# A change to a kernel

A Trainium2 kernel in Tile for eight cores. Each change is traced through the code before it is run; then its result is given, and at the end why.

## The inputs

From the reference program:

~~~python
D_MODEL = 2048
BATCH = 1
SEQ = 256
DEPTH = 1
D_MIX = D_MODEL
A_WIDTH = D_MIX // 2
A_HEADS = 8
A_HEAD_DIM = A_WIDTH // A_HEADS
IDX_HEADS = 16
IDX_DIM = 64
TOPK_MAX = 256
Q_BLOCK = 64
B_WIDTH = D_MIX - A_WIDTH
B_HEADS = 4
B_KEY_WIDTH = B_WIDTH // 2
B_DK = B_KEY_WIDTH // B_HEADS
B_DV = B_WIDTH // B_HEADS
GATE_RANK = 16
GATE_TEMP = 16.0
CHUNK = 64
NUM_BUCKETS = 32
MAX_DISTANCE = 128
EPS = 1e-6
IN_WIDTHS = (A_WIDTH, A_WIDTH, A_WIDTH, A_WIDTH,
             IDX_HEADS * IDX_DIM, IDX_DIM, IDX_HEADS,
             B_KEY_WIDTH, B_KEY_WIDTH, B_WIDTH, B_WIDTH,
             GATE_RANK)
IN_COLS = sum(IN_WIDTHS)
kernel_name = "hymba_dsa_gla_adaln_trunk"
_drawn_inputs = setup_float32
def setup_float32(seed: int = 0) -> dict:
    key = jax.random.key(0)
    ks = jax.random.split(key, 12)
    f32 = jnp.float32
    nrm = lambda k, shape, s: jax.random.normal(k, shape, f32) * s
    return {
        "x": nrm(ks[0], (BATCH, SEQ, D_MODEL), 1.0),
        "c": nrm(ks[1], (BATCH, D_MODEL), 1.0),
        "w_ada": nrm(ks[2], (DEPTH, D_MODEL, 3 * D_MODEL), 0.5 * D_MODEL ** -0.5),
        "b_ada": nrm(ks[3], (DEPTH, 3 * D_MODEL), 0.02),
        "norm_g": 1.0 + nrm(ks[4], (DEPTH, D_MODEL), 0.02),
        "w_in": nrm(ks[5], (DEPTH, D_MODEL, IN_COLS), D_MODEL ** -0.5),
        "w_alpha_up": nrm(ks[6], (DEPTH, GATE_RANK, B_KEY_WIDTH), GATE_RANK ** -0.5),
        "b_alpha": nrm(ks[7], (DEPTH, B_KEY_WIDTH), 0.02),
        "gla_g": 1.0 + nrm(ks[8], (DEPTH, B_DV), 0.02),
        "w_out": nrm(ks[9], (DEPTH, D_MIX, D_MODEL), D_MIX ** -0.5),
        "rel_bias": nrm(ks[10], (NUM_BUCKETS, A_HEADS), 0.5),
        "final_g": 1.0 + nrm(ks[11], (D_MODEL,), 0.02),
    }
def setup_float32(seed=0):
    import zlib
    import numpy as np
    out = dict(_drawn_inputs(seed))
    spreads = {}
    factors = {'b_ada': 3.811,
     'norm_g': 7.565,
     'b_alpha': 30.617,
     'gla_g': 33.376,
     'rel_bias': 3.618,
     'final_g': 8.644}
    for name, (base, spread) in spreads.items():
        noise = np.random.default_rng([zlib.crc32(name.encode()), seed]).standard_normal(out[name].shape)
        drawn = base * np.exp(spread * noise) if base else spread * noise
        out[name] = __import__('jax').numpy.asarray(drawn.astype(out[name].dtype))
    for name, factor in factors.items():
        out[name] = (out[name] * factor).astype(out[name].dtype)
    return out
def setup_inputs():
    return {k: jnp.asarray(v).astype(jnp.bfloat16) for k, v in setup_float32(0).items()}
~~~

## The kernel

This version passes the check below.

~~~python
import math
import numpy as np
from concourse import bass, mybir
from concourse import libnrt as L
BF = mybir.dt.bfloat16
F32 = mybir.dt.float32
SYNC = mybir.DependencyInfo(mybir.DependencyClass.Sync, mybir.DependencyReason.DATA)
ACT = mybir.ActivationFunctionType
OP = mybir.AluOpType
AX = mybir.AxisListType
GROUPS = [list(range(8))]
EIGHT = ("core_a", "core_b", "hbm")
NEG = -(2.0 ** 100)
TAKEN = -(2.0 ** 127)
CLAMP = 16.0 * 80.0
def input_shard_spec():
    return {
        "x": (None, None, EIGHT),
        "norm_g": (None, EIGHT),
        "w_alpha_up": (None, None, ("core_a", "core_b")),
        "b_alpha": (None, ("core_a", "core_b")),
        "gla_g": (None, "hbm"),
        "w_out": (None, None, EIGHT),
        "rel_bias": (None, EIGHT),
        "final_g": (EIGHT,),
    }
def bucket_bounds():
    d = np.arange(256)
    df = np.maximum(d, 1).astype(np.float32)
    large = 16 + (np.log(df / np.float32(16)) / np.float32(math.log(8.0)) * np.float32(16)).astype(np.int32)
    large = np.minimum(large, 31)
    return np.where(d < 16, d, large)
def onehot_table():
    b = bucket_bounds()
    t = np.zeros((33, 384), np.float32)
    for j in range(383):
        d = 255 - j
        if d >= 0:
            t[b[d], j] = 1.0
        else:
            t[32, j] = 1.0
    return t
def selection_table():
    t = np.zeros((128, 32), np.float32)
    for p in range(128):
        t[p, p % 32] = 1.0
    return t
def head_table():
    t = np.zeros((16, 16), np.float32)
    for c in range(4):
        for e in range(2):
            for g in range(2):
                t[4 * (2 * g + c // 2) + 2 * (c % 2) + e, 4 * c + 2 * g + e] = 1.0
    return t
def causal_table():
    t = np.where(np.arange(256)[None, :] <= np.arange(256)[:, None], 0.0, NEG).astype(np.float32)
    return t.reshape(2, 8, 16, 256).transpose(1, 0, 2, 3).reshape(256, 256).astype(mybir.dt.np(BF))
def decay_table():
    tri = np.zeros((128, 128), np.float32)
    for c in (0, 64):
        tri[c:c + 64, c:c + 64] = -np.triu(np.ones((64, 64)))
    mid, last = tri[:, [31, 95]], tri[:, [63, 127]]
    return np.concatenate([tri - np.repeat(mid, 64, axis=1), last - mid, last, mid], axis=1)
def packed_table():
    t = np.zeros((8, 128, 184), np.float32)
    t[:, :, 0:32] = selection_table()
    t[:, :, 32:166] = decay_table()
    t[:, 0:16, 166:182] = head_table()
    t[0::2, :, 182] = 128.0 ** -0.5
    t[1::2, :, 182] = 1.0
    for r in range(8):
        t[r, 2 * (r // 2):2 * (r // 2) + 2, 183] = 1.0 / 256.0
    return t.reshape(1024, 184)
def peer(arm, r):
    phys = L.logical_to_physical_core_id(arm.logical - arm.logical % 8 + r, arm.node_id_4)
    pa = L.PhysicalAddress.from_phys(phys, node_id=arm.node_id_4)
    return dict(pid=pa.pnc, routing_id=pa.rid, dma_engine_mask=L.get_dma_mask_from_physical(arm.pa.phys, phys))
def arrivals(arm, r):
    phys = L.logical_to_physical_core_id(arm.logical - arm.logical % 8 + r, arm.node_id_4)
    return L.get_dma_mask_from_physical(phys, arm.pa.phys).bit_count()
def kernel(tc, ins, outs):
    nc = tc.nc
    with (
        tc.sbuf_pool(name="sb", bufs=1) as sb,
        tc.tile_pool(name="ps", bufs=8, space=bass.MemoryType.PSUM) as ps,
        tc.tile_pool(name="dr", bufs=1, space=bass.MemoryType.DRAM) as dr,
    ):
        body(tc, nc, ins, outs[0], sb, ps, dr)
def body(tc, nc, ins, out, sb, ps, dr):
    pid = nc.sync.partition_id()
    pid_act = nc.scalar.partition_id()
    pid_ve = nc.vector.partition_id()
    par = pid % 2
    pair = pid // 2
    PE, DVE, ACTE, POOL, SP = (nc.tensor, nc.vector, nc.scalar, nc.gpsimd, nc.sync)
    onehot_d = nc.inline_tensor(onehot_table().astype(mybir.dt.np(BF)), name="onehot_tab")
    pack_d = nc.inline_tensor(packed_table(), name="pack_tab")
    causal_d = nc.inline_tensor(causal_table(), name="causal_tab")
    def bank(name):
        return ps.tile([128, 512], F32, name=name, tag="b")
    def bank16(name):
        return ps.tile([128, 1024], BF, name=name, tag="b")
    def tile(name, shape, dt=F32):
        return sb.tile(shape, dt, name=name)
    modc = tile("modc", [128, 4])
    hown = tile("hown", [128, 2, 256], BF)
    hT = [tile(f"hT{b}", [128, 8, 256], BF) for b in range(2)]
    ssx = tile("ssx", [128, 2])
    ssxall = tile("ssxall", [128, 8, 2])
    zst = tile("zst", [128, 8, 2, 2, 16])
    zq8 = tile("zq8", [128, 8, 64])
    ikst = tile("ikst", [128, 32])
    bast = tile("bast", [32, 32], BF)
    ikall = tile("ikall", [128, 8, 2, 16])
    baall = tile("baall", [32, 8, 2, 16], BF)
    zbst = tile("zbst", [128, 2, 256], BF)
    zrx = tile("zrx", [128, 2, 256], BF)
    wsl = tile("wsl", [128, 2, 96], BF)
    sp = tile("sp", [96, 8, 32])
    spall = tile("spall", [96, 8, 32])
    qk = tile("qk", [128, 2, 256], BF)
    vst = tile("vst", [128, 2, 256], BF)
    vv = tile("vv", [128, 2, 2, 128], BF)
    xst = tile("xst", [128, 2, 256], BF)
    qk = tile("qk", [128, 2, 256], BF)
    gg = tile("gg", [128, 2, 256])
    msk = tile("msk", [32, 256], BF)
    mall = tile("mall", [128, 2, 256], BF)
    ssrow = tile("ssrow", [1, 256], BF)
    ssall = tile("ssall", [8, 256], BF)
    mixb = tile("mixb", [128, 256], BF)
    mixball = tile("mixball", [128, 8, 256], BF)
    mixa = tile("mixa", [128, 2, 128], BF)
    mixaall = [tile(f"mixaall{t}", [128, 8, 128], BF) for t in range(2)]
    zall = [tile(f"zall{t}", [128, 8, 256], BF) for t in range(2)]
    zssall = [tile(f"zssall{t}", [128, 8]) for t in range(2)]
    shared = [t[:] for t in (ssxall, *hT, spall, zq8, ikall, baall, zrx, qk, vv, mall, ssall, mixball, *mixaall, *zall, *zssall)]
    E = mybir.EngineType
    with (
        tc.manual_schedule(engines={E.PE, E.DVE, E.Activation, E.Pool, E.SP}),
        tc.collective(replica_groups=GROUPS, shared_outs=shared, sems=20) as cc,
    ):
        (S_XS, S_H0, S_H1, S_WS, S_Z, S_ZB, S_X, S_V, S_M, S_SS, S_MB, S_MA0, S_MA1, S_O0, S_O1, S_Q0, S_Q1, S_IK, S_BA, LOC) = cc.sems
        sent = {r: 0 for r in range(8)}
        LINC = POOL.remote_dma_broadcast_local_sem_inc
        def bcast(dst, src, sem, **pat):
            for r in range(8):
                sent[r] += LINC
            return cc.remote_dma_broadcast_einops(dst, src, remote_sem=sem, local_sem=LOC, **pat)
        def exchange(sem, bufs, sends, wait=True):
            for arm in tc.SwitchCoreId([E.Pool], n=128):
                me = arm.logical % 8
                n = 0
                for r, dst, src in sends(me):
                    to = peer(arm, r)
                    cc.remote_dma(dst, src, remote_sem=sem, local_sem=LOC, **to)
                    n += to["dma_engine_mask"].bit_count()
                if arm.logical < 8:
                    sent[me] += n
                if wait:
                    arrived(arm, sem, bufs, sends)
        def arrived(arm, sem, bufs, sends):
            me = arm.logical % 8
            total = sum(arrivals(arm, s) for s in range(8) for r, _, _ in sends(s) if r == me)
            if total:
                cc.wait_inc(sem, total, acquire=bufs)
        def await_all(sem, bufs, sends):
            for arm in tc.SwitchCoreId([E.Pool], n=128):
                arrived(arm, sem, bufs, sends)
        flow = []
        def paced(inst, depth=5):
            if len(flow) >= depth:
                tc.add_manual_dep(inst.ins, flow[-depth], SYNC, reason="bounded number of loads in flight")
            flow.append(inst.ins.name)
        x_sb = tile("x_sb", [128, 2, 256], BF)
        crow = tile("crow", [16, 128], BF)
        brow = tile("brow", [1, 3, 256], BF)
        gcol = tile("gcol", [128, 2], BF)
        onehot = tile("onehot", [33, 384], BF)
        relb = tile("relb", [32, 1], BF)
        ACTE.dma_start(out=crow[:], in_=ins["c"][0].rearrange("(k p) -> k p", p=128))
        ACTE.dma_start(out=x_sb[:], in_=ins["x"][0].rearrange("(t p) d -> p t d", p=128))
        ACTE.preload_act_table_set("natural_log_exp_and_others")
        w_ada = ins["w_ada"][0].rearrange("(k p) c -> p k c", p=128)
        w_in = ins["w_in"][0].rearrange("(k p) c -> p k c", p=128)
        w_in_b = ins["w_in"][0].rearrange("(r b p) c -> p b r c", b=2, p=128)
        wss = tile("wss", [128, 16, 2, 256], BF)
        for kk in range(0, 16, 4):
            for j in range(2):
                paced(SP.dma_start(out=wss[:, kk:kk + 4, j, :],
                                   in_=w_ada[:, kk:kk + 4, bass.ds(pid * 256 + 2048 * j, 256)]), 5)
            if kk == 0:
                SP.dma_start(out=brow[:], in_=ins["b_ada"].rearrange("o (j c) -> o j c", j=3)[:, :, bass.ds(pid * 256, 256)])
            if kk == 4:
                SP.dma_start(out=gcol[:], in_=ins["norm_g"][0].rearrange("(k p) -> p k", p=128))
        SP.dma_start(out=wsl[:, :, 0:80], in_=w_in[:, bass.ds(pid * 2, 2), 5120:5200])
        SP.dma_start(out=wsl[:, :, 80:96], in_=w_in[:, bass.ds(pid * 2, 2), 8272:8288])
        ones = tile("ones", [128, 128], BF)
        DVE.memset(ones[:], 1.0)
        ones32 = tile("ones32", [128, 128])
        DVE.memset(ones32[:], 1.0)
        eps = tile("eps", [128, 1])
        DVE.memset(eps[:], 1e-6)
        qbias = tile("qbias", [128, 1])
        DVE.memset(qbias[:], -0.5 * math.log(128.0))
        ident = tile("ident", [128, 128], BF)
        POOL.affine_select(out=ident[:], in_=ones[:], pattern=[[-1, 128]], compare_op=OP.is_equal, fill=0.0,
                           base=0, channel_multiplier=1)
        relw = tile("relw", [33, 128], BF)
        POOL.memset(relw[:], NEG)
        walpha = tile("walpha", [33, 128], BF)
        POOL.memset(walpha[0:32], 0.0)
        ident32 = tile("ident32", [128, 128])
        DVE.tensor_copy(out=ident32[:], in_=ident[:])
        sq = tile("sq", [128, 2, 256], BF)
        for t in range(2):
            ACTE.activation(sq[:, t, :], x_sb[:, t, :], ACT.Square, accum_out=ssx[:, t:t + 1])
        cc.wait_inc(S_XS, bcast(ssxall[:], ssx[:], S_XS, repeat="R p f -> S p R f"), acquire=[ssxall[:]])
        for t in range(2):
            POOL.memset(zall[t][:], 0.0)
        wz, wx, wv, wy, wg, wo = (tile(n, [128, 16, 256], BF) for n in ("wz", "wx", "wv", "wy", "wg", "wo"))
        def load(dst, off, ks=(0, 4, 8, 12)):
            for k in ks:
                paced(SP.dma_start(out=dst[:, k:k + 4, :], in_=w_in_b[:, k // 8, k % 8:k % 8 + 4, bass.ds(off, 256)]))
        wz_off = pair * 256 + par * 1104 + 4096
        load(wz, wz_off, (0, 4, 8))
        csig = tile("csig", [16, 128])
        ACTE.activation(csig[:], crow[:], ACT.Exp, scale=-1.0)
        DVE.tensor_scalar(csig[:], csig[:], 1.0, None, OP.add)
        DVE.reciprocal(csig[:], csig[:])
        cact_r = tile("cact_r", [16, 128], BF)
        DVE.tensor_tensor(cact_r[:], csig[:], crow[:], OP.mult)
        pxt = bank16("pxt")
        for t in range(2):
            for b in range(2):
                PE.transpose(pxt[:, 256 * b + 128 * t:256 * b + 128 * (t + 1)], x_sb[:, t, 128 * b:128 * (b + 1)], ident[:])
        pcg = bank16("pcg")
        PE.transpose(pcg[:, 0:16], cact_r[:], ident[0:16, 0:16])
        cT = tile("cT", [128, 16], BF)
        DVE.tensor_copy(out=cT[:], in_=pcg[:, 0:16])
        pmod = bank("pmod")
        warm = bank("warm")
        def mod_cols(ks):
            for k in ks:
                for j in range(2):
                    for h in range(2):
                        c = 2 * j + h
                        PE.matmul(pmod[:, c:c + 1], lhsT=wss[:, k, j, 128 * h:128 * (h + 1)], rhs=cT[:, k:k + 1],
                                  start=(k == 0 and c == 0), stop=(k == 15 and c == 3))
                if k == 3:
                    for j in range(2):
                        for h in range(2):
                            PE.matmul(pmod[:, 2 * j + h:2 * j + h + 1], lhsT=brow[0:1, j, 128 * h:128 * (h + 1)],
                                      rhs=ones[0:1, 0:1], start=False, stop=False)
        def awake(n):
            for w in range(n):
                PE.matmul(warm[:], lhsT=wss[:, w, 0, 0:128], rhs=wss[:, w].rearrange("p a b -> p (a b)"), start=True, stop=True)
        mod_cols(range(0, 8))
        rsx = tile("rsx", [128, 2])
        rdg = tile("rdg", [128, 2, 128])
        rbc = tile("rbc", [128, 256])
        uT = tile("uT", [128, 2, 256])
        DVE.tensor_reduce(rsx[:], ssxall[:].rearrange("p r t -> p t r"), AX.X, OP.add)
        ACTE.activation(rsx[:], rsx[:], ACT.Ln, scale=1.0 / 2048, bias=eps[:, 0:1])
        ACTE.activation(rsx[:], rsx[:], ACT.Exp, scale=-0.5)
        for t in range(2):
            DVE.tensor_scalar(rdg[:, t, :], ident32[:], rsx[:, t:t + 1], None, OP.mult)
        prb = bank("prb")
        PE.matmul(prb[:, 0:256], lhsT=ones32[:], rhs=rdg[:].rearrange("p a b -> p (a b)"), start=True, stop=True)
        DVE.tensor_copy(out=rbc[:], in_=prb[:, 0:256])
        DVE.tensor_tensor(uT[:], pxt[:, 0:512].rearrange("p (b c) -> p b c", b=2),
                          rbc[:].unsqueeze(1).to_broadcast([128, 2, 256]), OP.mult)
        mod_cols(range(8, 12))
        awake(2)
        mod_cols(range(12, 16))
        DVE.scalar_tensor_tensor(out=modc[:, 0:2], in0=pmod[:, 2:4], scalar=1.0, in1=gcol[:], op0=OP.add, op1=OP.mult)
        DVE.tensor_copy(out=modc[:, 2:4], in_=pmod[:, 0:2])
        gates = {}
        def after(inst, gate):
            tc.add_manual_dep(inst.ins, gates[gate].ins.name, SYNC, reason="leave the queues to the exchange")
        DVE.tensor_scalar(hown[:, 0, :], uT[:, 0, :], modc[:, 0:1], modc[:, 2:3], OP.mult, OP.add)
        gates["h"] = ACTE.activation(hown[:, 1, :], uT[:, 1, :], ACT.Identity, bias=modc[:, 3:4], scale=modc[:, 1:2])
        for b in range(2):
            sem = (S_H0, S_H1)[b]
            cc.wait_inc(sem, bcast(hT[b][:], hown[:, b, :], sem, repeat="R p f -> S p R f"), acquire=[hT[b][:]])
        ACTE.dma_start(out=relb[:], in_=ins["rel_bias"][:, :])
        pack = tile("pack", [128, 184])
        causal = tile("causal", [32, 256], BF)
        glag = tile("glag", [128, 1], BF)
        fgb = tile("fgb", [128, 256], BF)
        ACTE.dma_start(out=onehot[:], in_=onehot_d[:, :])
        ACTE.dma_start(out=pack[:], in_=pack_d[bass.ds(pid_act * 128, 128), :])
        ACTE.dma_start(out=causal[:], in_=causal_d[bass.ds(pid_act * 32, 32), :])
        ACTE.dma_start(out=walpha[32:33, :], in_=ins["b_alpha"][:, :])
        ACTE.dma_start(out=glag[:], in_=ins["gla_g"].rearrange("o p -> p o"))
        ACTE.dma_start(out=walpha[16:32, :], in_=ins["w_alpha_up"][0])
        def by_rank(a):
            return a.rearrange("p (t r q) -> p r t q", t=2, r=8)
        awake(6)
        psm = bank("psm")
        for b in range(2):
            PE.matmul(psm[0:96, 0:256], lhsT=wsl[:, b, :], rhs=hown[:, b, :], start=(b == 0), stop=(b == 1))
        gates["s"] = DVE.tensor_copy(out=sp[:].rearrange("p r (t q) -> p r t q", t=2), in_=by_rank(psm[0:96, 0:256]))
        awake(1)
        cc.wait_inc(S_WS, bcast(spall[:], sp[:].rearrange("p r f -> p (r f)"), S_WS, rearrange="R p (S f) -> S p R f"), acquire=[spall[:]])
        POOL.tensor_copy(out=relw[0:32, :], in_=relb[:].to_broadcast([32, 128]))
        smc = tile("smc", [96, 32])
        DVE.tensor_reduce(smc[:], spall[:].rearrange("p r f -> p f r"), AX.X, OP.add)
        iwq = tile("iwq", [16, 32])
        for e in range(2):
            DVE.tensor_copy(out=ikst[64 * e:64 * (e + 1), :], in_=smc[0:64, :])
        DVE.tensor_copy(out=bast[:], in_=smc[64:96, :])
        DVE.tensor_copy(out=iwq[:], in_=smc[64:80, :])
        cc.wait_inc(S_IK, bcast(ikall[:].rearrange("p r t q -> p r (t q)"), ikst[:], S_IK, repeat="R p f -> S p R f"), acquire=[ikall[:]])
        cc.wait_inc(S_BA, bcast(baall[:].rearrange("p r t q -> p r (t q)"), bast[:], S_BA, repeat="R p f -> S p R f"), acquire=[baall[:]])
        sel, ntri, hsel, xscale = pack[:, 0:32], pack[:, 32:166], pack[0:16, 166:182], pack[:, 182:183]
        brep = tile("brep", [128, 384], BF)
        bd = dr.tile([128, 384], BF, name="bd")
        wv_off = pair * 256 + par * 4176 + 2048
        held = SP.dma_start(out=wz[:, 12:16, :], in_=w_in_b[:, 1, 4:8, bass.ds(wz_off, 256)])
        after(held, "h")
        paced(held)
        held = SP.dma_start(out=wv[:, 0:4, :], in_=w_in_b[:, 0, 0:4, bass.ds(wv_off, 256)])
        after(held, "s")
        paced(held)
        load(wv, wv_off, (4,))
        def hk(k):
            return hT[k // 8][:, k % 8, :]
        def columns(ps_of, w, js, ks):
            for k in ks:
                for j in js:
                    p, first, last = ps_of(j)
                    PE.matmul(p, lhsT=w[:, k, 128 * j:128 * (j + 1)], rhs=hk(k),
                              start=(k == 0 and first), stop=(k == 15 and last))
        pz = [bank("pz0"), bank("pz1")]
        z_of = lambda j: (pz[j][:, 0:256], True, True)
        columns(z_of, wz, (0, 1), range(0, 12))
        pb = bank("pb")
        PE.matmul(pb[:, 0:384], lhsT=relw[:], rhs=onehot[:], start=True, stop=True)
        columns(z_of, wz, (0, 1), range(12, 16))
        ACTE.copy(out=zst[:, :, 0], in_=by_rank(pz[0][:, 0:256]))
        gates["z"] = DVE.tensor_copy(out=zst[:, :, 1], in_=by_rank(pz[1][:, 0:256]))
        ACTE.copy(out=zbst[:, 0], in_=pz[0][:, 0:256])
        DVE.tensor_copy(out=zbst[:, 1], in_=pz[1][:, 0:256])
        ACTE.copy(out=brep[:], in_=pb[:, 0:384])
        baT = tile("baT", [33, 2, 8, 16], BF)
        POOL.memset(baT[32:33], 1.0)
        ACTE.copy(out=baT[0:32], in_=baall[:].rearrange("p r t q -> p t r q"))
        def zb_sends(me):
            p, i = me // 2, me % 2
            return [(2 * (2 * (p % 2) + j) + e, zrx[:, p // 2], zbst[:, j])
                    for j in range(2) for e in range(2)] if i == 1 else []
        cc.wait_inc(S_Z, bcast(zq8[:], zst[:].rearrange("p r j t q -> p (r j t q)"), S_Z, rearrange="R p (S f) -> S p R f"),
                    acquire=[zq8[:]])
        exchange(S_ZB, [zrx[:]], zb_sends)
        held = SP.dma_start(out=wv[:, 8:12, :], in_=w_in_b[:, 1, 0:4, bass.ds(wv_off, 256)])
        after(held, "z")
        paced(held)
        load(wv, wv_off, (12,))
        load(wx, pair * 256 + par * 1024)
        pv = bank("pv")
        def v_proj(ks):
            for k in ks:
                for t in range(2):
                    PE.matmul(pv[:, 256 * t:256 * (t + 1)], lhsT=hk(k)[:, 128 * t:128 * (t + 1)], rhs=wv[:, k, :],
                              start=(k == 0 and t == 0), stop=(k == 15 and t == 1))
        v_proj(range(0, 5))
        piw = bank("piw")
        for c in range(4):
            PE.matmul(piw[32 * c:32 * (c + 1), 0:4], lhsT=iwq[:], rhs=hsel[:, 4 * c:4 * (c + 1)],
                      start=True, stop=True)
        v_proj(range(5, 8))
        ppre = bank("ppre")
        for t in range(2):
            s = slice(128 * t, 128 * (t + 1))
            PE.matmul(ppre[:, s], lhsT=baT[:, t].rearrange("p r q -> p (r q)"), rhs=walpha[:], start=(t == 0), stop=(t == 1))
        meanw = tile("meanw", [8, 128], BF)
        zq = tile("zq", [128, 4, 64])
        DVE.tensor_copy(out=zq[:], in_=zq8[:].rearrange("p (a b) f -> p a b f", b=2)[:, :, 0, :])
        iwp = tile("iwp", [128, 4])
        DVE.tensor_copy(out=iwp[:], in_=piw[:, 0:4])
        selw = tile("selw", [128, 32])
        POOL.tensor_copy(out=meanw[:], in_=pack[0:8, 183:184].to_broadcast([8, 128]))
        DVE.tensor_scalar(selw[:], sel, iwp[:, 3:4], None, OP.mult)
        rl = tile("rl", [128, 4, 256])
        psc = [bank(f"psc{i}") for i in range(4)]
        for g in range(2):
            for e in range(2):
                PE.matmul(psc[2 * g + e][:, 0:256], lhsT=zq[64 * e:64 * (e + 1), 2 * g:2 * g + 2, :].rearrange("p a b -> p (a b)"),
                          rhs=ikall[64 * e:64 * (e + 1)].rearrange("p r t q -> p t r q"), start=True, stop=True)
        acc = tile("acc", [128, 256])
        DVE.tensor_scalar(acc[:], psc[0][:, 0:256], 0.0, iwp[:, 0:1], OP.max, OP.mult)
        for i in (1, 2, 3):
            ACTE.activation(rl[:, i, :], psc[i][:, 0:256], ACT.Relu)
            if i < 3:
                DVE.scalar_tensor_tensor(out=acc[:], in0=rl[:, i, :], scalar=iwp[:, i:i + 1], in1=acc[:], op0=OP.mult, op1=OP.add)
        v_proj(range(8, 10))
        psel = bank("psel")
        PE.matmul(psel[0:32, 0:256], lhsT=ident[0:32, 0:32], rhs=causal[:], start=True, stop=False)
        PE.matmul(psel[0:32, 0:256], lhsT=selw[:], rhs=rl[:, 3, :], start=False, stop=False)
        PE.matmul(psel[0:32, 0:256], lhsT=sel, rhs=acc[:], start=False, stop=True)
        v_proj(range(10, 13))
        la = tile("la", [128, 256])
        lr = tile("lr", [128, 256])
        lm = tile("lm", [128, 256])
        ACTE.activation(la[:], ppre[:, 0:256], ACT.Abs)
        ACTE.activation(la[:], la[:], ACT.Exp, scale=-1.0)
        ACTE.activation(lr[:], ppre[:, 0:256], ACT.Relu, scale=-1.0)
        ACTE.activation(la[:], la[:], ACT.Ln, bias=1.0)
        POOL.tensor_tensor(lm[:], la[:], lr[:], OP.add)
        pbc = bank("pbc")
        for t in range(2):
            PE.matmul(pbc[:, 134 * t:134 * (t + 1)], lhsT=lm[:, 128 * t:128 * (t + 1)], rhs=ntri, start=True, stop=True)
        v_proj(range(13, 16))
        for j, off in ((1, 7248), (0, 3072)):
            for k in range(0, 16, 4):
                if j == 0 and k == 0:
                    SP.dma_start(out=bd[:], in_=brep[:])
                paced(SP.dma_start(out=wy[:, k:k + 4, 128 * j:128 * (j + 1)],
                                   in_=w_in_b[:, k // 8, k % 8:k % 8 + 4, bass.ds(pid * 128 + off, 128)]))
        tb = tile("tb", [128, 256], BF)
        skew = bd[:].rearrange("p j -> (p j)")[127:127 + 383 * 128].rearrange("(p j) -> p j", j=383)
        SP.dma_start(out=tb[:], in_=skew[:, 0:256])
        SP.dma_start(out=fgb[:], in_=ins["final_g"].rearrange("(o p) -> o p", o=1).to_broadcast([128, 256]))
        def load_wg(ks):
            for k in ks:
                yield SP.dma_start(out=wg[:, k:k + 4, :], in_=w_ada[:, k:k + 4, bass.ds(pid * 256 + 4096, 256)])
        for inst in load_wg((0, 4)):
            paced(inst, 4)
        bc = tile("bc", [128, 2, 134])
        dd = tile("dd", [128, 2, 128])
        ACTE.copy(out=bc[:], in_=pbc[:, 0:268].rearrange("p (a b) -> p a b", a=2))
        work = tile("work", [32, 256])
        top = tile("top", [32, 8, 8])
        for i in range(8):
            src = work[:] if i else psel[0:32, 0:256]
            DVE.max(out=top[:, i, :], in_=src)
            DVE.match_replace(out=work[:], in_to_replace=top[:, i, :], in_values=src, imm_value=TAKEN)
            if i == 1:
                DVE.tensor_scalar(dd[:], bc[:, :, 0:128], CLAMP, -CLAMP, OP.min, OP.max)
        DVE.tensor_scalar(msk[:], work[:], TAKEN, NEG, OP.not_equal, OP.mult)
        wlm = tile("wlm", [128, 3, 2, 2])
        def v_sends(me):
            p, i = me // 2, me % 2
            return [(2 * p + j, vv[:, i, t, :], vst[:, t, 128 * j:128 * (j + 1)]) for j in range(2) for t in range(2)]
        ACTE.activation(wlm[:].rearrange("p w t c -> p t w c"), bc[:, :, 128:134].rearrange("p t (w c) -> p t w c", w=3), ACT.Exp, scale=1.0 / 16)
        wl = wlm[:].rearrange("p w t c -> p w (t c)")
        ddf = dd[:].rearrange("p a b -> p (a b)")
        eq = tile("eq", [128, 256])
        ek = tile("ek", [128, 256])
        qt = tile("qt", [128, 256], BF)
        kd = tile("kd", [128, 384], BF)
        qd = tile("qd", [128, 256], BF)
        kt = tile("kt", [128, 256], BF)
        ACTE.activation(ek[:], ddf, ACT.Exp, scale=-1.0 / 16)
        ACTE.activation(eq[:], ddf, ACT.Exp, scale=1.0 / 16, bias=qbias[:, 0:1])
        POOL.tensor_tensor(kt[:], ek[:], zrx[:, 1], OP.mult)
        POOL.tensor_tensor(qt[:], eq[:], zrx[:, 0], OP.mult)
        ACTE.copy(out=vst[:], in_=pv[:].rearrange("p (j t) -> p j t", j=2))
        wk = tile("wk", [128, 2, 2])
        ACTE.activation(wk[:, 0, 0:1], wlm[:, 0, 0, 0:1], ACT.Copy, scale=wlm[:, 1, 0, 1:2])
        ACTE.copy(out=wk[:, 0, 1:2], in_=wlm[:, 0, 0, 1:2])
        ACTE.activation(wk[:, 1, :], wk[:, 0, :], ACT.Copy, scale=wlm[:, 1, 1, 0:1])
        exchange(S_V, [vv[:]], v_sends, wait=False)
        kd_w = ((0, wk[:, 0, 0:1]), (1, wk[:, 0, 1:2]), (0, wk[:, 1, 0:1]), (1, wk[:, 1, 1:2]), (0, wl[:, 0, 0:1]), (2, wl[:, 0, 2:3]))
        for n, (j, w) in enumerate(kd_w):
            if n < 4:
                ACTE.activation(kd[:, 64 * n:64 * (n + 1)], kt[:, 64 * j:64 * (j + 1)], ACT.Copy, scale=w)
            else:
                POOL.tensor_scalar(kd[:, 64 * n:64 * (n + 1)], kt[:, 64 * j:64 * (j + 1)], w, None, OP.mult)
        for j in range(1, 4):
            c = slice(64 * j, 64 * (j + 1))
            ACTE.activation(qd[:, c], qt[:, c], ACT.Copy, scale=wl[:, 2, j:j + 1])
        px = [bank("px0"), bank("px1")]
        x_of = lambda j: (px[j][:, 0:256], True, True)
        await_all(S_V, [vv[:]], v_sends)
        columns(x_of, wx, (0, 1), range(0, 10))
        pkt = bank16("pkt")
        for n in range(2):
            PE.transpose(pkt[:, 128 * n:128 * (n + 1)], kd[:, 128 * n:128 * (n + 1)], ident[:])
            PE.transpose(pkt[0:64, 256 + 128 * n:384 + 128 * n], kd[:, 256 + 64 * n:320 + 64 * n], ident[:])
        pat = bank("pat")
        for t in range(2):
            s = slice(128 * t, 128 * (t + 1))
            PE.matmul(pat[:, s], lhsT=kt[:, s], rhs=qt[:, s], start=True, stop=True)
        ktT = tile("ktT", [128, 4, 128], BF)
        atf = tile("atf", [128, 2, 128], BF)
        ACTE.copy(out=ktT[:, 0:2], in_=pkt[:, 0:256].rearrange("p (a b) -> p a b", a=2))
        ACTE.copy(out=ktT[0:64, 2:4], in_=pkt[0:64, 256:512].rearrange("p (a b) -> p a b", a=2))
        ACTE.copy(out=atf[:], in_=pat[:, 0:256].rearrange("p (a b) -> p a b", a=2))
        atm = tile("atm", [128, 2, 128], BF)
        for t in range(2):
            POOL.affine_select(out=atm[:, t, :], in_=atf[:, t, :], pattern=[[1, 128]], compare_op=OP.is_ge, fill=0.0,
                               base=0, channel_multiplier=-1)
        POOL.memset(atm[0:64, :, 64:128], 0.0)
        columns(x_of, wx, (0, 1), range(10, 16))
        ACTE.activation(xst[:, 0, :], px[0][:, 0:256], ACT.Copy, scale=xscale)
        gates["x"] = DVE.tensor_scalar(xst[:, 1, :], px[1][:, 0:256], xscale, None, OP.mult)
        for n, inst in enumerate(load_wg((8, 12))):
            if n == 0:
                after(inst, "x")
            paced(inst, 3)
        def x_sends(me):
            p, i = me // 2, me % 2
            return [(2 * p + j, qk[:, i, :], xst[:, j, :]) for j in range(2)]
        inc = sum(bcast(mall[:, t, :], msk[16 * t:16 * (t + 1), :], S_M, repeat="R q s -> S (R q) s") for t in range(2))
        exchange(S_X, [qk[:]], x_sends, wait=False)
        gcf = tile("gcf", [128, 1])
        stm = tile("stm", [128, 3, 128], BF)
        pu = bank("pu")
        PE.matmul(pu[:, 0:128], lhsT=ktT[0:64, 2, :], rhs=vv[0:64, 1, 0, :], start=True, stop=False)
        PE.matmul(pu[:, 128:256], lhsT=ktT[:, 0, :], rhs=vv[:, 1, 0, :], start=False, stop=False)
        PE.matmul(pu[:, 256:384], lhsT=ktT[:, 1, :], rhs=vv[:, 1, 0, :], start=False, stop=False)
        PE.matmul(pu[:, 256:384], lhsT=ktT[0:64, 3, :], rhs=vv[0:64, 1, 1, :], start=False, stop=True)
        ACTE.copy(out=stm[:], in_=pu[:, 0:384].rearrange("p (a b) -> p a b", a=3))
        ACTE.copy(out=gcf[:], in_=glag[:])
        py1 = bank("py1")
        y_of = lambda j: (py1[:, 0:256], True, True)
        columns(y_of, wy, (1,), range(0, 4))
        sge = tile("sge", [128, 2, 256])
        def silu(p, j, c):
            ACTE.activation(sge[:, j, c], p, ACT.Exp, scale=-1.0)
            ACTE.activation(sge[:, j, c], sge[:, j, c], ACT.Ln, bias=1.0)
            ACTE.activation(sge[:, j, c], sge[:, j, c], ACT.Exp, scale=-1.0)
        po = bank("po")
        for t in range(2):
            s = slice(128 * t, 128 * (t + 1))
            PE.matmul(po[:, s], lhsT=vv[:, 1, t, :], rhs=atm[:, t, :], start=(t == 0), stop=False)
        for j in (1, 2, 3):
            s = slice(64 * j, 64 * (j + 1))
            PE.matmul(po[:, s], lhsT=stm[:, j - 1, :], rhs=qd[:, s], start=False, stop=(j == 3))
        osq = tile("osq", [128, 256], BF)
        og = tile("og", [128, 256])
        ACTE.activation(osq[:], po[:, 0:256], ACT.Square)
        columns(y_of, wy, (1,), range(4, 8))
        pss = bank("pss")
        PE.matmul(pss[0:1, 0:256], lhsT=ones[:, 0:1], rhs=osq[:], start=True, stop=True)
        gates["ss"] = ACTE.copy(out=ssrow[:], in_=pss[0:1, 0:256])
        inc_ss = bcast(ssall[:], ssrow[:], S_SS, repeat="R p f -> S (R p) f")
        await_all(S_X, [qk[:]], x_sends)
        cc.wait_inc(S_M, inc, acquire=[mall[:]])
        cc.wait_inc(S_SS, inc_ss, acquire=[ssall[:]])
        columns(y_of, wy, (1,), range(8, 16))
        tbm = tile("tbm", [128, 2, 256], BF)
        DVE.tensor_tensor(tbm[:, 0, 0:128], mall[:, 0, 0:128], tb[:, 128:256], OP.add)
        DVE.tensor_tensor(tbm[:, 1, :], mall[:, 1, :], tb[:], OP.add)
        ACTE.activation(sge[:, 1], py1[:, 0:256], ACT.Exp, scale=-1.0)
        ACTE.activation(sge[:, 1], sge[:, 1], ACT.Ln, bias=1.0)
        py0 = [bank("py00"), bank("py01")]
        def y0(t, ks):
            for k in ks:
                PE.matmul(py0[t][:, 0:128], lhsT=wy[:, k, 0:128], rhs=hk(k)[:, 128 * t:128 * (t + 1)],
                          start=(k == 0), stop=(k == 15))
        ACTE.activation(sge[:, 1], sge[:, 1], ACT.Exp, scale=-1.0)
        nmx = tile("nmx", [128, 2])
        sm = tile("sm", [128, 2])
        pr = tile("pr", [128, 384], BF)
        dg = tile("dg", [128, 2, 128], BF)
        pT = tile("pT", [128, 384], BF)
        lsl = [slice(0, 128), slice(128, 384)]
        plg = [bank("plg0"), bank("plg1")]
        def logits(t):
            n = 128 * (t + 1)
            PE.matmul(plg[t][:, 0:n], lhsT=ident[:], rhs=tbm[:, t, 0:n], start=True, stop=False)
            PE.matmul(plg[t][:, 0:n], lhsT=qk[:, 0, 128 * t:128 * (t + 1)], rhs=qk[:, 1, 0:n], start=False, stop=True)
        def weights(t):
            n = 128 * (t + 1)
            DVE.tensor_reduce(nmx[:, t:t + 1], plg[t][:, 0:n], AX.X, OP.max, negate=True)
            ACTE.activation(pr[:, lsl[t]], plg[t][:, 0:n], ACT.Exp, bias=nmx[:, t:t + 1], accum_out=sm[:, t:t + 1])
        def inverse(t):
            DVE.reciprocal(sm[:, t:t + 1], sm[:, t:t + 1])
            DVE.tensor_scalar(dg[:, t, :], ident[:], sm[:, t:t + 1], None, OP.mult)
        pgt = bank("pgt")
        def gate_columns(ks):
            for k in ks:
                for h in range(2):
                    PE.matmul(pgt[:, h:h + 1], lhsT=wg[:, k, 128 * h:128 * (h + 1)], rhs=cT[:, k:k + 1],
                              start=(k == 0 and h == 0), stop=False)
        y0(0, range(0, 8))
        logits(0)
        logits(1)
        pms = bank("pms")
        PE.matmul(pms[:, 0:256], lhsT=meanw[:], rhs=ssall[:], start=True, stop=True)
        rr = tile("rr", [128, 256])
        weights(0)
        ACTE.activation(rr[:], pms[:, 0:256], ACT.Ln, bias=eps[:, 0:1])
        ACTE.activation(rr[:], rr[:], ACT.Exp, scale=-0.5)
        weights(1)
        DVE.tensor_tensor(gg[:, 1, :], py1[:, 0:256], sge[:, 1, :], OP.mult)
        DVE.scalar_tensor_tensor(out=og[:], in0=po[:, 0:256], scalar=gcf[:, 0:1], in1=gg[:, 1, :], op0=OP.mult, op1=OP.mult)
        DVE.tensor_tensor(mixb[:], og[:], rr[:], OP.mult)
        cc.wait_inc(S_MB, bcast(mixball[:], mixb[:], S_MB, repeat="R p f -> S p R f"), acquire=[mixball[:]])
        inverse(0)
        wo_v = ins["w_out"][0].rearrange("(k p) c -> p k c", p=128)
        for k in (8, 12, 0, 4):
            inst = SP.dma_start(out=wo[:, k:k + 4, :], in_=wo_v[:, k:k + 4, :])
            if k == 8:
                after(inst, "ss")
            paced(inst, 4)
        ppt = [bank("ppt0"), bank("ppt1")]
        poa = [bank("poa0"), bank("poa1")]
        def turn(t, copy):
            n = 128 * (t + 1)
            for b in range(t + 1):
                PE.matmul(ppt[t][:, 128 * b:128 * (b + 1)], lhsT=pr[:, 128 * (t + b):128 * (t + b + 1)], rhs=dg[:, t, :],
                          start=(b == 0), stop=(b == t))
            copy(out=pT[:, lsl[t]], in_=ppt[t][:, 0:n])
        def apply(t):
            for b in range(t + 1):
                PE.matmul(poa[t][:, 0:128], lhsT=vv[:, 0, b, :], rhs=pT[:, 128 * (t + b):128 * (t + b + 1)],
                          start=(b == 0), stop=(b == t))
        def mix(t):
            c = slice(128 * t, 128 * (t + 1))
            DVE.tensor_tensor(gg[:, 0, c], py0[t][:, 0:128], sge[:, 0, c], OP.mult)
            DVE.tensor_tensor(mixa[:, t, :], poa[t][:, 0:128], gg[:, 0, c], OP.mult)
            sem = (S_MA0, S_MA1)[t]
            cc.wait_inc(sem, bcast(mixaall[t][:], mixa[:, t, :], sem, repeat="R p f -> S p R f"), acquire=[mixaall[t][:]])
        y0(0, range(8, 16))
        c0 = slice(0, 128)
        c1 = slice(128, 256)
        gate_columns(range(0, 16))
        for h in range(2):
            PE.matmul(pgt[:, h:h + 1], lhsT=brow[0:1, 2, 128 * h:128 * (h + 1)], rhs=ones[0:1, 0:1],
                      start=False, stop=(h == 1))
        gtc = tile("gtc", [128, 2])
        gdg = tile("gdg", [128, 2, 128], BF)
        ACTE.copy(out=gtc[:], in_=pgt[:, 0:2])
        silu(py0[0][:, 0:128], 0, c0)
        turn(0, DVE.tensor_copy)
        inverse(1)
        for h in range(2):
            DVE.tensor_scalar(gdg[:, h, :], ident[:], gtc[:, h:h + 1], None, OP.mult)
        y0(1, range(0, 6))
        pg = bank("pg")
        gbc = tile("gbc", [128, 256], BF)
        wog = tile("wog", [128, 16, 256], BF)
        def gated(k):
            DVE.tensor_tensor(wog[:, k:k + 4, :], wo[:, k:k + 4, :], gbc[:].unsqueeze(1).to_broadcast([128, 4, 256]), OP.mult)
        apply(0)
        turn(1, ACTE.copy)
        PE.matmul(pg[:, 0:256], lhsT=ones[:], rhs=gdg[:].rearrange("p a b -> p (a b)"), start=True, stop=True)
        ACTE.copy(out=gbc[:], in_=pg[:, 0:256])
        y0(1, range(6, 16))
        mix(0)
        gated(8)
        apply(1)
        silu(py0[1][:, 0:128], 0, c1)
        gated(12)
        mix(1)
        for k in (0, 4):
            gated(k)
        pyo = [bank("pyo0"), bank("pyo1")]
        awake(2)
        def wo_x(t):
            PE.matmul(pyo[t][:, 0:256], lhsT=ident[:], rhs=x_sb[:, t, :], start=True, stop=False)
        def wo_a(t, last=False):
            for r in range(8):
                PE.matmul(pyo[t][:, 0:256], lhsT=mixaall[t][:, r, :], rhs=wog[:, r, :], start=False, stop=(last and r == 7))
        def wo_b(t, last=False):
            for r in range(8):
                PE.matmul(pyo[t][:, 0:256], lhsT=mixball[:, r, 128 * t:128 * (t + 1)], rhs=wog[:, 8 + r, :],
                          start=False, stop=(last and r == 7))
        zss = tile("zss", [128, 2])
        zsq = tile("zsq", [128, 256], BF)
        fs = tile("fs", [128, 2])
        res = tile("res", [128, 2, 2048], BF)
        out_v = out[0].rearrange("(t p) d -> p t d", p=128)
        def o_sends(t):
            return lambda me: [(0, zall[t][:, me], zall[t][:, 0])] if me else []
        def gather(t):
            DVE.tensor_tensor(zall[t][:, 0, :], pyo[t][:, 0:256], fgb[:], OP.mult)
            exchange((S_O0, S_O1)[t], [zall[t][:]], o_sends(t), wait=False)
            ACTE.activation(zsq[:], pyo[t][:, 0:256], ACT.Square, accum_out=zss[:, t:t + 1])
            sem = (S_Q0, S_Q1)[t]
            cc.wait_inc(sem, bcast(zssall[t][:].unsqueeze(2), zss[:, t:t + 1], sem, repeat="R p f -> S p R f"), acquire=[zssall[t][:]])
        def scale_of(t):
            DVE.tensor_reduce(fs[:, t:t + 1], zssall[t][:], AX.X, OP.add)
            ACTE.activation(fs[:, t:t + 1], fs[:, t:t + 1], ACT.Ln, scale=1.0 / 2048, bias=eps[:, 0:1])
            ACTE.activation(fs[:, t:t + 1], fs[:, t:t + 1], ACT.Exp, scale=-0.5)
        def result(t):
            r_v = res[:, t, :].rearrange("p (r c) -> p r c", r=8)
            DVE.tensor_scalar(r_v[:, 0:6], zall[t][:, 0:6], fs[:, t:t + 1], None, OP.mult)
            ACTE.activation(r_v[:, 6:8], zall[t][:, 6:8], ACT.Copy, scale=fs[:, t:t + 1])
            SP.dma_start(out=out_v[:, t, :], in_=res[:, t, :])
        wo_x(0)
        wo_x(1)
        wo_b(0)
        wo_a(0, True)
        wo_b(1)
        wo_a(1, True)
        gather(0)
        await_all(S_O0, [zall[0][:]], o_sends(0))
        scale_of(0)
        gather(1)
        result(0)
        await_all(S_O1, [zall[1][:]], o_sends(1))
        scale_of(1)
        result(1)
        for arm in tc.SwitchCoreId([E.Pool], n=128):
            cc.wait_inc(LOC, sent[arm.logical % 8], block_collective=True)
~~~

## The check

Each version is built for the chip and then run in the instruction-level simulator with its race detector on. The run must end, and the outputs must be finite and agree with the reference within bounds. A version can fail by a data race, a semaphore race, a deadlock, NaN or inf, wrong values, a read of memory that it has not written, or a refusal by the build. The simulator fills memory that was never written with NaN and refuses most reads of bytes that still belong to an earlier tile. Tile gives a tile its slot at its first write; tiles of one tag take their slots in the order in which the code first writes them, while other ready work may be reordered; a deadlock over slots is found when the kernel is built. The race detector takes semaphore waits and drains, with what follows from them, as order. Queue order serves between TensorE's matmuls and transposes, except in the row-tile case below; on another engine it does not order a compute instruction's write after an earlier compute instruction's read, whatever the distance. It also counts as data races, when nothing orders them, two engines on one PSUM bank and 32-partition quadrant, reads included; two matmuls from different row tiles of one tiling mode into one bank and quadrant; and two Pool instructions in which different Q7 cores both read or both write the same 16 partitions, the cores being counted from each operand's start partition. A wait on an engine's compute instruction covers its earlier compute instructions. Most reads of SBUF or PSUM bytes last written under another tensor's name are refused, padding included.

## Change 1, to the kernel above

~~~diff
--- before.py
+++ after.py
@@ -544,14 +544,11 @@
         tbm = tile("tbm", [128, 2, 256], BF)
         DVE.tensor_tensor(tbm[:, 0, 0:128], mall[:, 0, 0:128], tb[:, 128:256], OP.add)
         DVE.tensor_tensor(tbm[:, 1, :], mall[:, 1, :], tb[:], OP.add)
-        ACTE.activation(sge[:, 1], py1[:, 0:256], ACT.Exp, scale=-1.0)
-        ACTE.activation(sge[:, 1], sge[:, 1], ACT.Ln, bias=1.0)
         py0 = [bank("py00"), bank("py01")]
         def y0(t, ks):
             for k in ks:
                 PE.matmul(py0[t][:, 0:128], lhsT=wy[:, k, 0:128], rhs=hk(k)[:, 128 * t:128 * (t + 1)],
                           start=(k == 0), stop=(k == 15))
-        ACTE.activation(sge[:, 1], sge[:, 1], ACT.Exp, scale=-1.0)
         nmx = tile("nmx", [128, 2])
         sm = tile("sm", [128, 2])
         pr = tile("pr", [128, 384], BF)
@@ -576,27 +573,6 @@
                 for h in range(2):
                     PE.matmul(pgt[:, h:h + 1], lhsT=wg[:, k, 128 * h:128 * (h + 1)], rhs=cT[:, k:k + 1],
                               start=(k == 0 and h == 0), stop=False)
-        y0(0, range(0, 8))
-        logits(0)
-        logits(1)
-        pms = bank("pms")
-        PE.matmul(pms[:, 0:256], lhsT=meanw[:], rhs=ssall[:], start=True, stop=True)
-        rr = tile("rr", [128, 256])
-        weights(0)
-        ACTE.activation(rr[:], pms[:, 0:256], ACT.Ln, bias=eps[:, 0:1])
-        ACTE.activation(rr[:], rr[:], ACT.Exp, scale=-0.5)
-        weights(1)
-        DVE.tensor_tensor(gg[:, 1, :], py1[:, 0:256], sge[:, 1, :], OP.mult)
-        DVE.scalar_tensor_tensor(out=og[:], in0=po[:, 0:256], scalar=gcf[:, 0:1], in1=gg[:, 1, :], op0=OP.mult, op1=OP.mult)
-        DVE.tensor_tensor(mixb[:], og[:], rr[:], OP.mult)
-        cc.wait_inc(S_MB, bcast(mixball[:], mixb[:], S_MB, repeat="R p f -> S p R f"), acquire=[mixball[:]])
-        inverse(0)
-        wo_v = ins["w_out"][0].rearrange("(k p) c -> p k c", p=128)
-        for k in (8, 12, 0, 4):
-            inst = SP.dma_start(out=wo[:, k:k + 4, :], in_=wo_v[:, k:k + 4, :])
-            if k == 8:
-                after(inst, "ss")
-            paced(inst, 4)
         ppt = [bank("ppt0"), bank("ppt1")]
         poa = [bank("poa0"), bank("poa1")]
         def turn(t, copy):
@@ -615,39 +591,65 @@
             DVE.tensor_tensor(mixa[:, t, :], poa[t][:, 0:128], gg[:, 0, c], OP.mult)
             sem = (S_MA0, S_MA1)[t]
             cc.wait_inc(sem, bcast(mixaall[t][:], mixa[:, t, :], sem, repeat="R p f -> S p R f"), acquire=[mixaall[t][:]])
-        y0(0, range(8, 16))
+        def gated(k):
+            DVE.tensor_tensor(wog[:, k:k + 4, :], wo[:, k:k + 4, :], gbc[:].unsqueeze(1).to_broadcast([128, 4, 256]), OP.mult)
         c0 = slice(0, 128)
         c1 = slice(128, 256)
+        rr = tile("rr", [128, 256])
+        gtc = tile("gtc", [128, 2])
+        gdg = tile("gdg", [128, 2, 128], BF)
+        gbc = tile("gbc", [128, 256], BF)
+        wog = tile("wog", [128, 16, 256], BF)
+        logits(0)
+        logits(1)
+        ACTE.activation(sge[:, 1], py1[:, 0:256], ACT.Exp, scale=-1.0)
+        weights(0)
+        ACTE.activation(sge[:, 1], sge[:, 1], ACT.Ln, bias=1.0)
+        weights(1)
+        ACTE.activation(sge[:, 1], sge[:, 1], ACT.Exp, scale=-1.0)
+        inverse(0)
+        y0(0, range(0, 16))
+        turn(0, DVE.tensor_copy)
+        DVE.tensor_tensor(gg[:, 1, :], py1[:, 0:256], sge[:, 1, :], OP.mult)
+        pms = bank("pms")
+        PE.matmul(pms[:, 0:256], lhsT=meanw[:], rhs=ssall[:], start=True, stop=True)
+        ACTE.activation(rr[:], pms[:, 0:256], ACT.Ln, bias=eps[:, 0:1])
+        DVE.scalar_tensor_tensor(out=og[:], in0=po[:, 0:256], scalar=gcf[:, 0:1], in1=gg[:, 1, :], op0=OP.mult, op1=OP.mult)
+        ACTE.activation(rr[:], rr[:], ACT.Exp, scale=-0.5)
+        inverse(1)
+        gates["mb"] = DVE.tensor_tensor(mixb[:], og[:], rr[:], OP.mult)
+        cc.wait_inc(S_MB, bcast(mixball[:], mixb[:], S_MB, repeat="R p f -> S p R f"), acquire=[mixball[:]])
+        wo_v = ins["w_out"][0].rearrange("(k p) c -> p k c", p=128)
+        for k in (8, 12, 0, 4):
+            inst = SP.dma_start(out=wo[:, k:k + 4, :], in_=wo_v[:, k:k + 4, :])
+            if k == 8:
+                after(inst, "ss")
+            if k == 4:
+                after(inst, "mb")
+            paced(inst, 4)
         gate_columns(range(0, 16))
         for h in range(2):
             PE.matmul(pgt[:, h:h + 1], lhsT=brow[0:1, 2, 128 * h:128 * (h + 1)], rhs=ones[0:1, 0:1],
                       start=False, stop=(h == 1))
-        gtc = tile("gtc", [128, 2])
-        gdg = tile("gdg", [128, 2, 128], BF)
+        apply(0)
+        silu(py0[0][:, 0:128], 0, c0)
         ACTE.copy(out=gtc[:], in_=pgt[:, 0:2])
-        silu(py0[0][:, 0:128], 0, c0)
-        turn(0, DVE.tensor_copy)
-        inverse(1)
+        mix(0)
         for h in range(2):
             DVE.tensor_scalar(gdg[:, h, :], ident[:], gtc[:, h:h + 1], None, OP.mult)
-        y0(1, range(0, 6))
+        y0(1, range(0, 4))
+        turn(1, ACTE.copy)
+        y0(1, range(4, 16))
         pg = bank("pg")
-        gbc = tile("gbc", [128, 256], BF)
-        wog = tile("wog", [128, 16, 256], BF)
-        def gated(k):
-            DVE.tensor_tensor(wog[:, k:k + 4, :], wo[:, k:k + 4, :], gbc[:].unsqueeze(1).to_broadcast([128, 4, 256]), OP.mult)
-        apply(0)
-        turn(1, ACTE.copy)
         PE.matmul(pg[:, 0:256], lhsT=ones[:], rhs=gdg[:].rearrange("p a b -> p (a b)"), start=True, stop=True)
+        apply(1)
+        ACTE.activation(sge[:, 0, c1], py0[1][:, 0:128], ACT.Exp, scale=-1.0)
         ACTE.copy(out=gbc[:], in_=pg[:, 0:256])
-        y0(1, range(6, 16))
-        mix(0)
+        ACTE.activation(sge[:, 0, c1], sge[:, 0, c1], ACT.Ln, bias=1.0)
+        ACTE.activation(sge[:, 0, c1], sge[:, 0, c1], ACT.Exp, scale=-1.0)
         gated(8)
-        apply(1)
-        silu(py0[1][:, 0:128], 0, c1)
-        gated(12)
         mix(1)
-        for k in (0, 4):
+        for k in (12, 0, 4):
             gated(k)
         pyo = [bank("pyo0"), bank("pyo1")]
         awake(2)
~~~

### Trace

1. Hunks in order.
 - Hunk 1: the three `sge[:, 1]` activations (Exp from `py1`, Ln, Exp) leave their place after `tbm`.
 - Hunk 2: the block with `y0(0, range(0, 8))`, `logits`, `pms`, `weights`, `gg[:, 1]`, `og`, `mixb`, the S_MB broadcast, `inverse(0)` and the `wo` loads is removed here.
 - Hunk 3: `gated`, `rr`, `gtc`, `gdg`, `gbc`, `wog` are declared earlier. The removed work returns in a new order, with `y0(0, range(0, 16))` in one piece and `turn(0)` ahead of `pms`. The new gate `"mb"` sits on the `mixb` product, and `wo` load k=4 waits on it. `mix(0)` moves ahead of `gdg`, and `y0(1)` splits at 4 instead of 6. The silu of `py0[1]` is written out around the `gbc` copy. `gated(12)` follows `mix(1)`.
 - PSUM tag `b` (8 slots) and semaphores S_MB, S_MA0, S_MA1 are touched by order only. No shape changes.

2. Names. Is anything used before Python defines it? `turn`, `apply`, `mix`, `logits`, `weights`, `inverse`, `gate_columns` and `silu` are all defined above the new block. `gated` reads `wog`, `wo`, `gbc`, and its first call comes after all are bound. `wo_v` is bound before its loop, `gates["mb"]` before `after(inst, "mb")`. Each moved tile is declared once. Closed.

3. PSUM slots. First writes from here are: plg0, plg1, py00, ppt0, pms, pgt, poa0, py01, ppt1, pg, poa1, pyo0, pyo1. `warm` was written early and is written again in the late `awake(2)`, so it holds one slot throughout. `py1` and `po` are also live on entry; `pss` ends with the `ssrow` copy, which needs nothing from this block.
 - At py00: warm, py1, po, plg0, plg1, py00, six.
 - At ppt0: seven, if plg0 and plg1 still count.
 - At pms: eight at most. plg0 was already read out, since `turn(0)` reads `pr`, and plg1's readers are `weights(1)`, earlier in code on DVE and ACT.
 - At pgt: plg0 and plg1 are gone, leaving warm, py1, po, py00, ppt0, pms, pgt, seven even if none of the others is freed.
 - At poa0: eight.
 - At py01: py1's last reader is the `gg[:, 1]` product, po's is `og`, ppt0's is the `pT` copy, pms's is the rr Ln. All are earlier in code and none needs py01.
 - At ppt1, pg, poa1: the live set is warm, py01, ppt1, pg, poa1, with py00, poa0 and pgt leaving through `mix(0)` and `gtc`.
 - At pyo0 and pyo1: warm, both pyo, and what is left of py01, poa1; within eight.
 No first write needs a release that lies behind it.

4. Could the queues wait in a circle?
 - PE: logits 0, logits 1, y0(0), turn 0, pms, gate columns, apply 0, y0(1, 0..3), turn 1, y0(1, 4..15), pg, apply 1.
 - DVE: nmx0, nmx1, reciprocal 0, dg0, pT copy, gg1, og, reciprocal 1, dg1, mixb, mix 0, gdg, gated 8, mix 1, gated 12, 0, 4.
 - ACT: Exp(py1), pr0, Ln, pr1, Exp, rr Ln, rr Exp, silu c0, gtc, pT copy 1, Exp(py01), gbc, Ln, Exp.
 Turn 0 needs dg0 and pr0, both produced from logits 0. The rr Ln needs pms, which follows turn 0 on PE, and turn 0 needs nothing from rr. `mix(0)` needs apply 0 and silu c0; apply 0 needs the pT copy, ahead on DVE. `gdg` needs `gtc`, which waits only for the gate columns. Turn 1 needs dg1, ahead of mixb. `pg` needs gdg. `apply(1)` needs ACT's copy, which needs turn 1. Every arrow points to an earlier line in code, so no circle.

5. SP queue. `wo` loads run k=8 (after `ss`), 12, 0, then 4 after `mb`. Does the stall on `mb` hold something that `mb` needs? `mixb` needs og, rr, and through them py1, po and ssall; their weights on SP (`wy` for py1) were loaded before. Only the `result` stores stand behind k=4, and they are needed by nothing earlier. `wg` 8 and 12 precede too, so the gate columns do not wait on this stall. `paced(inst, 4)` points to earlier loads only. Closed.

6. Collective order. Pool meets S_MB, then S_MA0, then S_MA1, as before, once each. The broadcasts run the same number of times, so `sent` and the final LOC wait keep their totals. All eight cores run one order, and each wait comes after that core's own send. The destinations mixball, mixaall0, mixaall1 are read only in wo_a and wo_b. No new increment meets an old wait.

7. Values. Is any producer now behind its consumer?
 - `gg[:, 1]` follows the third `sge[:, 1]` activation in code.
 - `turn(0)` follows `inverse(0)` and `weights(0)`; `turn(1)` follows `inverse(1)`, which follows `weights(1)`.
 - `mix(1)` follows the written-out silu over c1, whose steps are Exp(-x), Ln(1+e), Exp(-), the same as `silu`.
 - `gated(8)` follows the `gbc` copy; the gated calls cover 8, 12, 0, 4, all four groups of `wog`.
 - y0(0) covers k 0..15 in one call; y0(1) covers 0..3 and 4..15, with start at 0 and stop at 15.
 The turn 1 matmuls between the halves write another bank. The Trainium skill's PSUM page says `first_mm` clears bits over its own bank and quadrants, so py01's sum survives.

8. Bank conflicts. py1: ACT Exp reads, then DVE reads for gg1, which depends on sge made from that Exp. po: the ACT Square came before `ssrow`; DVE reads it in og, and Tile serialises same-bank pairs of two engines. py00: silu's Exp, then DVE's mix through sge. plg: the DVE maximum feeds the ACT bias. pms: ACT only. pgt: the K=1 matmuls on `brow` follow 128-row matmuls into one bank, from row 0 as well, as one tile's accumulation. Closed.

9. In-place writes. The `sge[:, 1]` chain now has ACT `pr` work between its steps, on other tiles. `sm[:, 0:1]` is inverted on DVE while ACT writes `sm[:, 1:2]`; these are different columns of one tile, and Tile tracks dependencies on any overlap. `pT` columns 0:128 and 128:384 are disjoint between turns.

10. Weighing. The change is a reordering with one added wait. The riskiest new access is the first write of `pms` behind `ppt0`, with plg0, plg1, py1, po, py00 and warm counted; it closes at eight slots, and `weights(1)` releases plg1 ahead of it. The next is the `mb` wait on SP, closed by `mixb` needing no later load. The forecast is a pass.

Verdict before the run: it passes the check (chance of passing: 90 in 100).

### Result

The version passed the check.

## Why change 1 passed

A near version read memory that it had not written, or went out of bounds:

~~~text
concourse.bass_interp.WorkerFailure: Worker process crashed during simulation: 2 (exit code 1), 5 (exit code 1), 6 (exit code 1), 8 (exit code 1)
Worker 2 raised RuntimeError: Attempt to read data for sbuf tensor wo_199 (id: 62) accessed memory that's uninitialized
(The other workers' errors are in this exception's `raised`, and on stderr.)
~~~

From that version to this one:

~~~diff
--- before.py
+++ after.py
@@ -620,4 +620,12 @@
         gates["mb"] = DVE.tensor_tensor(mixb[:], og[:], rr[:], OP.mult)
         cc.wait_inc(S_MB, bcast(mixball[:], mixb[:], S_MB, repeat="R p f -> S p R f"), acquire=[mixball[:]])
+        wo_v = ins["w_out"][0].rearrange("(k p) c -> p k c", p=128)
+        for k in (8, 12, 0, 4):
+            inst = SP.dma_start(out=wo[:, k:k + 4, :], in_=wo_v[:, k:k + 4, :])
+            if k == 8:
+                after(inst, "ss")
+            if k == 4:
+                after(inst, "mb")
+            paced(inst, 4)
         gate_columns(range(0, 16))
         for h in range(2):
@@ -642,12 +650,4 @@
         gated(8)
         mix(1)
-        wo_v = ins["w_out"][0].rearrange("(k p) c -> p k c", p=128)
-        for k in (8, 12, 0, 4):
-            inst = SP.dma_start(out=wo[:, k:k + 4, :], in_=wo_v[:, k:k + 4, :])
-            if k == 8:
-                after(inst, "ss")
-            if k == 4:
-                after(inst, "mb")
-            paced(inst, 4)
         for k in (12, 0, 4):
             gated(k)
~~~

The easiest break is the first read of `wo`. `gated(8)` reads `wo[:, k:k + 4, :]`, and its only writer is the load loop `inst = SP.dma_start(out=wo[:, k:k + 4, :], in_=wo_v[:, k:k + 4, :])`. Tile derives a read-after-write wait only from a writer traced before the reader, so the loop has to stand above `gated(8)` in code. Here it stands right after the S_MB `cc.wait_inc`, ahead of `gate_columns` and of every `gated` call; all four groups 8, 12, 0 and 4 are therefore written and waited for.

The near version has the same loop, with the same gates and pacing, between `mix(1)` and `for k in (12, 0, 4):`. There `gated(8)` was traced with no writer of `wo` before it, and workers stopped; worker 2's message names `wo_199` as uninitialized. The message does not give the instruction, but `gated(8)` is the only reader of `wo` above the moved loop, so it is the likely one.

The added `after(inst, "mb")` cannot close a circle: `mixb` needs `og` and `rr`, which need no load queued behind `wo` group 4. The eight PSUM slots suffice, since each tile whose slot is needed has its last reader earlier in code.

The trace in hindsight. The forecast was right. Steps 3, 4 and 5 carry it, for slots, queues and the `mb` wait. Step 7 asks for a producer behind its consumer and checks `gated(8)` only against "the `gbc` copy"; the order of the `wo` loads against `gated(8)`, which the near version breaks, is not tested there, and step 5 covers only the stall. Step 10 ranks `pms` as riskiest and omits that read.

Step 3's "the live set is warm, py01, ppt1, pg, poa1" holds: py0, ppt and poa are created early, but slots come at first write, and `poa1` is first written by `apply(1)`, after `pg`. 

The pass settles the slot and deadlock doubts; timing on a chip is not run.

To carry over. When DMA loads and the vector operations that read them are moved in one reordering, check for each group that the load's line stands above the first reading line, since Tile orders a read only after writes already traced.
